# A change to a kernel

A Trainium2 kernel in raw Bass. Each change is traced through the code before it is run; then its result is given, and at the end why.

## The inputs

From the reference program:

~~~python
D_MODEL = 1024
BATCH = 1
SEQ = 512
DEPTH = 1
DEC_BATCH = 1
DEC_SEQ = 64
PAST_LEN = 256
CHUNK = 64
Q_BLOCK = 128
MLA_HEADS = 4
QK_NOPE = 128
QK_ROPE = 64
V_HEAD = 128
Q_LORA = 768
KV_LORA = 256
ROPE_BASE = 10000.0
GMLP_HEADS = 4
GMLP_HEAD_DIM = 128
GMLP_CHUNK = 128
MLA_WIDTH = MLA_HEADS * V_HEAD
GMLP_WIDTH = GMLP_HEADS * GMLP_HEAD_DIM
D_MIX = MLA_WIDTH + GMLP_WIDTH
D_IN = Q_LORA + KV_LORA + QK_ROPE + 2 * GMLP_WIDTH
PEER_HEADS = 8
N_KEYS = 128
N_EXPERTS = N_KEYS * N_KEYS
PEER_TOPK = 16
D_KEY = 256
PEER_BLOCK = 128
DEEPNORM_ALPHA = (2 * DEPTH) ** 0.25
DEEPNORM_BETA = (8 * DEPTH) ** -0.25
EPS = 1e-6
NEG = -1e30
kernel_name = 'hymba_mla_gmlp_peer_deepnorm_stream_step'
_drawn_inputs = setup_inputs
def setup_inputs(seed: int = 0) -> dict:
    key = jax.random.key(seed)
    ks = iter(jax.random.split(key, 40))
    def nrm(shape, s=1.0):
        return jax.random.normal(next(ks), shape, jnp.float32) * s
    L = DEPTH
    D = D_MODEL
    return {
        'x_prompt': nrm((BATCH, SEQ, D)),
        'x_sample': nrm((DEC_BATCH, DEC_SEQ, D)),
        'cache_ckv': nrm((L, DEC_BATCH, PAST_LEN, KV_LORA)),
        'cache_krope': nrm((L, DEC_BATCH, PAST_LEN, QK_ROPE)),
        'c_prompt': nrm((BATCH, D)),
        'c_sample': nrm((DEC_BATCH, D)),
        'ln_in_g': 1.0 + nrm((D,), 0.05),
        'ln_in_b': nrm((D,), 0.02),
        'w_ada': nrm((L, D, 6 * D), 0.2 * D ** -0.5),
        'b_ada': nrm((L, 6 * D), 0.01),
        'w_in': nrm((L, D, D_IN), D ** -0.5),
        'g_q': 1.0 + nrm((L, Q_LORA), 0.05),
        'g_kv': 1.0 + nrm((L, KV_LORA), 0.05),
        'w_uq': nrm((L, Q_LORA, MLA_HEADS * (QK_NOPE + QK_ROPE)), Q_LORA ** -0.5),
        'w_uk': nrm((L, KV_LORA, MLA_HEADS * QK_NOPE), KV_LORA ** -0.5),
        'w_uv': nrm((L, KV_LORA, MLA_HEADS * V_HEAD), DEEPNORM_BETA * KV_LORA ** -0.5),
        'g_v': 1.0 + nrm((L, GMLP_WIDTH), 0.05),
        'b_v': nrm((L, GMLP_WIDTH), 0.02),
        'w_s': nrm((L, GMLP_HEADS, GMLP_CHUNK, GMLP_CHUNK), 0.5 * GMLP_CHUNK ** -0.5),
        'b_s': 1.0 + nrm((L, GMLP_HEADS, GMLP_CHUNK), 0.01),
        'g_out_a': 1.0 + nrm((L, MLA_WIDTH), 0.05),
        'g_out_b': 1.0 + nrm((L, GMLP_WIDTH), 0.05),
        'w_o': nrm((L, D_MIX, D), DEEPNORM_BETA * D_MIX ** -0.5),
        'ln1_g': 1.0 + nrm((L, D), 0.05),
        'ln1_b': nrm((L, D), 0.02),
        'w_pq': nrm((L, D, PEER_HEADS * D_KEY), D ** -0.5),
        'sub_keys': nrm((L, PEER_HEADS, 2, N_KEYS, D_KEY // 2), (D_KEY // 2) ** -0.5),
        'peer_u': nrm((L, N_EXPERTS, D), D ** -0.5),
        'peer_v': nrm((L, N_EXPERTS, D), DEEPNORM_BETA),
        'ln2_g': 1.0 + nrm((L, D), 0.05),
        'ln2_b': nrm((L, D), 0.02),
    }
def setup_inputs(seed=0):
    import zlib
    import numpy as np
    out = dict(_drawn_inputs(seed))
    spreads = {}
    factors = {'b_v': 2.973, 'b_s': 3.676, 'ln2_b': 2.773}
    for name, (base, spread) in spreads.items():
        noise = np.random.default_rng([zlib.crc32(name.encode()), seed]).standard_normal(out[name].shape)
        drawn = base * np.exp(spread * noise) if base else spread * noise
        out[name] = __import__('jax').numpy.asarray(drawn.astype(out[name].dtype))
    for name, factor in factors.items():
        out[name] = (out[name] * factor).astype(out[name].dtype)
    return out
~~~

## The kernel

This version passes the check below. Parts that the changes do not touch are left out, as marked.

~~~python
from contextlib import ExitStack
import concourse.bass as bass
from concourse import mybir
F32 = mybir.dt.float32
F32R = mybir.dt.float32r
U32 = mybir.dt.uint32
ALU = mybir.AluOpType
ACT = mybir.ActivationFunctionType
AX = mybir.AxisListType
P = 128
D = 1024
KD = D // P
SEQ, DEC, PAST = 512, 64, 256
T = SEQ + DEC
# ... lines 15 to 17 left out
NT = len(TILES)
# ... lines 19 to 21 left out
HEADS, NOPE, ROPE, VH = 4, 128, 64, 128
QL, KVL = 768, 256
# ... lines 24 to 34 left out
Z_CKV, Z_KR, Z_GU, Z_GV, Z_N = QK, QK + CK, QK + CK + 1, QK + CK + 1 + GH, QK + CK + 1 + 2 * GH
# ... lines 36 to 38 left out
for _name, _n in VEC_LEN.items():
# ... lines 40 to 47 left out
PTILES = [(0, P), (P, P), (2 * P, P), (3 * P, CHUNK), (T - P, P)]
NPT = len(PTILES)
NDT = 3
ND = NDT * P
HALF, FULL = NDT, NDT + 1
# ... lines 53 to 55 left out
VAR_AT = {c: i + 1 for i, c in enumerate([("centre", FULL), ("var", FULL), ("centre", HALF), ("var", HALF), ("centre", 0), ("var", 0),
# ... lines 57 to 79 left out
CHOSEN = (FULL, HALF, 0, 1, 2)
assert early_by(ND // 4 - 1) == 2 * NGR
GB = 6
RING = 4
ORDER = dict(ada=2 * KD, w_in=Z_KR, w_in2=Z_N - Z_KR, w_uq=6, ada2=8, w_o=1, ada3=4, w_o2=1, ada4=4, w_o3=1, ada5=4,
# ... lines 85 to 97 stand in the diff
GATING_HIGH = (3, GROUP_AT, GROUP_AT + 4, GROUP_AT + 8)
SINGLE = 8
SH1, SC1, GT1, SH2, SC2, GT2 = (KD * i for i in range(6))
def wait(eng, sem, value):
    if not (isinstance(value, int) and value <= 0):
        eng.wait_ge(sem, value)
# ... lines 104 to 117 left out
    def __init__(self, at, i=None, by=0):
        self.at, self.i, self.by = at, i, by
    def __call__(self, times=1, plus=0):
        at = self.at * times + plus
# ... lines 122 to 127 left out
class Chain:
    def __init__(self, eng, sem):
        self.eng, self.sem, self.n = eng, sem, 0
    def __call__(self, ins):
        ins.then_inc(self.sem, 1)
        self.n += 1
        self.eng.wait_ge(self.sem, self.n)
def build(nc, a):
    with ExitStack() as ctx:
        def sem(name):
            return ctx.enter_context(nc.semaphore(name))
        base = 16512
        def at(name, shape, offset, dt=F32):
            return nc.alloc_sbuf_tensor_at(name, shape, dt, offset=base + offset)
        o = 0
        regions = {}
        for name, size in dict(consts=NCONST * 4, vecs=NVEC * 4, ones=512, mod=96 * 4, small=2048, x0=KD * T * 4,
                               hi=KD * T * 4, lo=KD * T * 4, wraw=RING * 4096, wsplit=4 * 4096,
# ... lines 146 to 151 left out
        R = regions
# ... lines 153 to 159 left out
        rstd = at("rstd", [P, NT], R["small"] + 192)
        std = at("std", [P, NT], R["small"] + 224)
        negmax = at("negmax", [P, 32], R["small"] + 256)
# ... lines 163 to 167 left out
        x1_gb = at("x1_gb", [P, 2 * KD], R["small"] + 896)
        fold = at("fold", [P, 2], R["small"] + 960)
        silu_pad = at("silu_pad", [P, KD, 32], R["small"] + 1024)
        x0T = at("x0T", [P, KD, T], R["x0"])
# ... lines 172 to 177 stand in the diff
        x_tok = at("x_tok", [P, NT, D], R["z"])
        val = at("val", [P, VT, HEADS * VH], R["z"])
        r_T = at("r_T", [P, KD, T], R["z"])
        h2T = at("h2T", [P, KD, T], R["z"] + KD * T * 4)
# ... lines 182 to 190 left out
        pq_hi = at("pq_hi", [P, D], R["p"], F32R)
        pq_lo = at("pq_lo", [P, D], R["p"] + 4096, F32R)
        v_tok = at("v_tok", [P, NT, GH * P], R["hi"])
        wsT = at("wsT_sb", [P, GH, P], R["hi"] + 10240)
        bs = at("bs_sb", [P, GH, P], R["hi"] + 12288)
# ... lines 196 to 199 left out
        B = R["z"]
        gt2_main = at("gt2_main", [P, KD, T], R["lo"])
# ... lines 202 to 231 left out
        top_f = at("top_f", [P, NPT, HP, TOPK], B + 94208)
        sel = at("sel", [P, ND], B + 99328)
        h2_half = at("h2_half", [P, D], B + 100864)
        gate_all = at("gate_all", [P, NGR // 2, 4, 3], B + 104960)
        one_i = at("one_i", [P, 4, 4, NK], R["wsplit"])
        one_j = at("one_j", [P, 4, 4, NK], R["wsplit"] + 8192)
        e_hi = at("e_hi", [P, 2, D // 2], B + 105728, F32R)
        e_lo = at("e_lo", [P, 2, D // 2], B + 109824, F32R)
        v_raw = at("v_raw", [P, 3, D], B)
        v_hi = at("v_hi", [P, 2, D], B + 12288, F32R)
        v_lo = at("v_lo", [P, 2, D], B + 20480, F32R)
        ga_hi = at("ga_hi", [P, GROUP, ND], B + 28672, F32R)
        ga_lo = at("ga_lo", [P, GROUP, ND], B + 34816, F32R)
        g_in = at("g_in", [P, 2, NG, GROUP, GS], B + 40960)
        gath = at("gath", [P, GB, D], B + 53248)
        f_full = at("f_full", [P, D], B + 89088)
        f_half = at("f_half", [P, D], B + 93184)
        a_early = at("a_early", [P, 2, ND], B + 97280)
        a_g = at("a_g", [P, 2, ND], B + 105728)
        ga32 = at("ga32", [P, 2, ND], B + 108800)
        act_v = at("act_v", [P, NGR // 2, PER], B + 111872)
        act_g = at("act_g", [P, NGR // 2, PER], B + 112640)
        idx12 = at("idx12", [P, 2, PER], B + 113920, U32)
        act12 = at("act12", [P, 2, PER], B + 114016)
# ... lines 256 to 262 stand in the diff
        perm = consts[:, C_PERM:C_PERM + P]
        cosT = consts[:, C_COS:C_COS + T]
        sinT = consts[:, C_SIN:C_SIN + T]
        iota = consts[:, C_IOTA:C_IOTA + NK]
# ... lines 267 to 273 stand in the diff
        names = """lo_odd silu adaused adaev adat var std xn xT x0e x0o mod h32 hhi hlo whi wlo wused evac sqz rowsA
            cqrow vsum vc2 vvarr vn cqn cqhi cqlo ckvn swap rot gsum gsumev kmm kev vmm vev vtt vte gmm bt sc
            mx ex pn pt pte pv pve rowsB rowr sqa sqb mhi mlo m mean1 rc1 sq1 var1 varr h2 h2hi h2lo smm h2t
# ... lines 277 to 283 stand in the diff
        s_v = [sem(f"v_landed{i}") for i in range(GROUP)]
        s_gi = [sem(f"gates_landed{i}") for i in range(2)]
        s_gw = [sem(f"gates_written{i}") for i in range(2)]
        s_e = [sem(f"early_landed{i}") for i in range(2)]
        s_eo = [sem(f"early_written{i}") for i in range(2)]
        s_er = [sem(f"early_read{i}") for i in range(2)]
# ... lines 290 to 292 left out
        END = {n: SPLIT_AT[n] + ORDER[n] for n in ORDER}
        N_LIN = END["w_pq2"]
        G_PQ = SPLIT_AT["w_pq"]
# ... lines 296 to 298 left out
        MIX = list(range(HEADS, KD)) + list(range(HEADS))
        LACED = range(FIRST["ada2"] // 4, FIRST["ada7"] // 4)
# ... lines 301 to 329 left out
        def _(sp):
            def stream(name, dram):
                width = WIDTH[name] * P
                g0 = RING_AT[name]
# ... lines 334 to 340 stand in the diff
                        wait(sp, s["wlo"], b + (g0 - RING - RING_AT[held] + SPLIT_AT[held] + 1))
                    sp.dma_start(w_raw[:, slot, 0:width], dram[b]).then_inc(s_w[slot], 16)
                in_steps(sp, ORDER[name], RING, load)
# ... lines 344 to 350 stand in the diff
                    if b + 2 < NGR:
                        sp.wait_ge(s["elo"], 2 * b + 2)
                        load_early(b + 2)
                    sp.wait_ge(s["eg"], b + 1)
                    sp.dma_start(early[b], e_out[:, b % 2]).then_inc(s_eo[b % 2], 16)
            def load_early(b):
                sp.dma_start(w_raw[:, 2 + b % 2], a["peer_uT"][GROUP * b + EARLY]).then_inc(s_e[b % 2], 16)
            def load_u(g, par, j):
                wait(sp, s["ulo"], g(EARLY, j + 1 - EARLY))
                sp.dma_start(w_raw[:, j], a["peer_uT"][g(GROUP, j)]).then_inc(s_u[j], 16)
            sp.wait_ge(s["wlo"], N_LIN)
# ... lines 362 to 366 left out
            def load_v(g, e):
                wait(sp, s["vlo"], g(GROUP, e + 1 - GROUP))
                src = a["peer_v"].rearrange("(b p) n -> b p n", p=P)[g(GROUP, e)]
                sp.dma_start(v_slot(e), src).then_inc(s_v[e], 16)
            def opening_weights(s0, s1):
                src = gates.rearrange("s j (b i) t -> b j s (i t)", i=GROUP)[0]
                sp.dma_start(g_in[:, 0, s0:s1].rearrange("p s i t -> p s (i t)"), src[:, s0:s1]).then_inc(s_gi[0], 16)
            def load_weights(g, par):
                wait(sp, s["ga"], g(GROUP, -GROUP))
                src = gates.rearrange("s j (b i) t -> b j s (i t)", i=GROUP)[g()]
                sp.dma_start(g_in[:, par].rearrange("p s i t -> p s (i t)"), src).then_inc(s_gi[par], 16)
                sp.dma_start(a_early[:, par], early[g()]).then_inc(s_er[par], 16)
            for i in range(2):
                sp.wait_ge(s_gw[i], 16 * len(range(i, OPEN, 2)))
            opening_weights(0, OPEN)
            sp.wait_ge(s["chose"], NPT)
            sp.wait_ge(s_eo[0], 16)
            sp.dma_start(a_early[:, 0], early[0]).then_inc(s_er[0], 16)
            sp.wait_ge(s["elo"], 2 * NGR)
            load_u(Step(0), 0, 2)
            for i in range(2):
                sp.wait_ge(s_gw[i], 16 * len(range(i, NG - 1, 2)))
# ... lines 389 to 393 left out
            sp.wait_ge(s_gw[1], 16 * len(range(1, NG, 2)))
            for i in range(2):
                sp.wait_ge(s_eo[i], 16 * len(range(i, NGR, 2)))
            sp.wait_ge(s["sele"], NDT)
            def sp_step(g, par, half, edge=None):
# ... lines 399 to 407 left out
                load_weights(after, 1 - par)
                load_u(after, 1 - par, 2)
                for e in range(3):
# ... lines 411 to 424 stand in the diff
            sp.wait_ge(s["ft"], 1)
            store(1)
            sp.wait_ge(s["y"], 3)
# ... lines 428 to 434 stand in the diff
            def low_parts(name, b0=0, b1=None):
                kk = WIDTH[name]
                for b in range(b0, ORDER[name] if b1 is None else b1):
                    slot, g = (RING_AT[name] + b) % RING, (SPLIT_AT[name] + b) % 2
                    wait(pool, s["wlo"], SPLIT_AT[name] + b)
                    pool.wait_ge(s["whi"], SPLIT_AT[name] + b + 1)
                    nc.gpsimd.tensor_tensor(w_lo[:, g, 0:kk * P], w_raw[:, slot, 0:kk * P],
                                            w_hi[:, g, 0:kk * P].bitcast(F32), ALU.subtract).then_inc(s["wlo"], 1)
            def low_blocks(src, high, n):
                for k in range(1, n, 2):
                    pool.wait_ge(s[high], k + 1)
                    nc.gpsimd.tensor_tensor(act_lo[:, k], src[:, k], act_hi[:, k].bitcast(F32), ALU.subtract).then_inc(s["lo_odd"], 1)
# ... lines 447 to 457 stand in the diff
            low_parts("w_uq", 0, 1)
            low_blocks(tmp, "cqhi", QK)
            low_parts("w_uq", 1)
            pool.wait_ge(s["wused"], END["w_uq"])
            pool.dma_start(wsT[:], a["wsT"]).then_inc(s_gm, 16)
            pool.dma_start(bs[:], a["b_s"].partition_broadcast(P)).then_inc(s_gm, 16)
            pool.wait_ge(s["vte"], NT)
            pool.dma_start(a["new_v"], v_tok[0:DEC, SAMPLE, :]).then_inc(s["out"], 16)
            for t, (t0, n) in enumerate(TILES):
# ... lines 467 to 476 left out
            for name in GATING:
                low_parts(name)
            low_parts("w_o5", 0, 1)
# ... lines 480 to 487 left out
            pool.dma_start(skT[:], a["skT"]).then_inc(s_sk, 16)
            low_parts("w_pq2")
            pool.wait_ge(s_const, 32)
            def offsets(r):
                w = r % 4
                wait(pool, s["gmat"], r - 3)
# ... lines 494 to 518 left out
            for j in range(2):
                pool.wait_ge(s["uhi"], j + 1)
                nc.gpsimd.tensor_tensor(w_lo[:, j], w_raw[:, j], w_hi[:, j].bitcast(F32), ALU.subtract).then_inc(s["ulo"], 1)
# ... lines 522 to 531 left out
                    pool.wait_ge(s["gd"], g(PER, u - GB + 1))
                    if looped:
                        pool.sem_inc(s["group"], 1)
                    gather(table, par, u)
# ... lines 536 to 545 stand in the diff
        @block.tensor
        def _(pe):
            def mm(out, lhsT, rhs, start, stop):
                return nc.tensor.matmul(out, lhsT, rhs, start=start, stop=stop)
            def ada_strip(g, n, bank):
                if n == 0:
                    wait(pe, s["adaev"], g)
                part = max((k for k in FIRST if k.startswith("ada") and FIRST[k] <= 4 * g), key=FIRST.get)
# ... lines 554 to 562 stand in the diff
                for n in range(4 * q, 4 * q + 4):
                    ada_strip(g, n, bank)
            def ada_rows(g, bank=7):
                for q in range(2):
                    ada_quad(g, q, bank)
            def ada_columns(g, out):
                pe.wait_ge(s["adaev"], g + 1)
                for j in range(4):
                    ins = mm(out[:, 2 * j:2 * j + 2], cond[:, j * P:(j + 1) * P], fold[:], True, True)
                ins.then_inc(s["adat"], 1)
            pe.wait_ge(s["silu"], 2)
            def opening_ada(g):
                ada_rows(g)
                if g == 0:
# ... lines 577 to 587 stand in the diff
                for t, (t0, n) in enumerate(TILES):
                    out = ps[:, b0, t0:t0 + n] if t < SAMPLE else ps[:, b0 + 1, 0:DEC]
                    ins = nc.tensor.transpose(out, x_tok[0:n, t, k * P:(k + 1) * P], ident[0:n, 0:n])
                ins.then_inc(s["xT"], 1)
            opening_ada(3)
            def linear(name, ready, behind=None, at={}):
                kk, s0 = WIDTH[name], SPLIT_AT[name]
                def one(b, u):
# ... lines 596 to 600 left out
                    wait(pe, s["evac"], b + s0 - 1)
                    for half, (c0, c1) in enumerate(HALVES):
                        n = 0
                        for k in range(kk):
                            if first and half == 0 and ready == "h":
                                pe.wait_ge(s["hlo"], k + 1)
                            elif first and half == 0 and ready is not None:
                                if k % 2:
                                    pe.wait_ge(s["lo_odd"], ODD[ready] + k // 2 + 1)
                                else:
                                    pe.wait_ge(s[ready + "lo"], k // 2 + 1)
# ... lines 612 to 658 left out
            pe.wait_ge(s_cache, 32)
            pe.wait_ge(s_ukv, 32)
# ... lines 661 to 685 left out
            pe.wait_ge(s_gm, 32)
# ... lines 687 to 751 left out
            def gating_group(n, out, moved):
                tl = n // 4
                if n % 4 == 0:
                    pe.wait_ge(s["wlo"], SPLIT_AT["w_o"] + tl + 1)
                wait(pe, s["gsumev"], moved)
# ... lines 757 to 805 left out
            def sum_residual(b, u):
                pe.wait_ge(s["evac"], b + SPLIT_AT["w_o"] + 1)
# ... lines 808 to 817 left out
            for b in range(KD):
                tl = 4 + b // 2
                if b % 2 == 0:
                    pe.wait_ge(s["wlo"], SPLIT_AT["w_o"] + tl + 1)
                if b == 0:
                    pe.wait_ge(s["gsumev"], 16)
                wait(pe, s["evac"], SPLIT_AT["w_o"] + b - 1)
# ... lines 825 to 834 left out
            def opening_queries():
# ... lines 836 to 838 left out
                for k in range(KD):
                    pe.wait_ge(s["h2lo"], k + 1)
                    c = slice(k * P, (k + 1) * P)
                    for b in range(2):
                        g = G_PQ + b
                        hi, lo = (w_hi[:, g % 2, c], w_lo[:, g % 2, c]) if b else (pq_hi[:, c], pq_lo[:, c])
# ... lines 845 to 866 left out
            def sub_scores(b, u):
                if b == 0:
                    pe.wait_ge(s_sk, 16)
                    pe.wait_ge(s["mod"], 4)
                pe.wait_ge(s["evac"], b + G_PQ + 1)
                wait(pe, s["top1"], b - 1)
# ... lines 873 to 881 left out
            def transpose_choices(t):
                t0, n = PTILES[t]
                pe.wait_ge(s["chose"], CHOSEN.index(t) + 1)
                wait(pe, s["onehot"], (t - 1) * P // 4)
# ... lines 886 to 900 left out
            def early_products(n0, n1):
                for n in range(n0, n1):
# ... lines 903 to 905 left out
                    if h == 0:
                        wait(pe, s["eg"], b - 1)
# ... lines 908 to 919 left out
            for r in range(ND // 4):
# ... lines 921 to 923 left out
                wait(pe, s["gst"], r - 1)
# ... lines 925 to 942 left out
            def activations(g, par, j):
                w = (par + j) % 2
                pe.wait_ge(s["ulo"], g(EARLY, j + 1))
                wait(pe, s["ag"], g(EARLY, j - 1))
# ... lines 947 to 957 left out
            def pe_step(g, par, half, edge=None):
# ... lines 959 to 968 left out
                if edge == "tail":
                    pe.wait_ge(s["var2"], VAR_AT["centre", FULL])
# ... lines 971 to 973 left out
                if edge != "tail":
                    activations(g, par, 2)
                    if edge == "first":
                        pe.wait_ge(s["eg"], NGR)
                        pe.wait_ge(s["chose"], NPT)
# ... lines 979 to 986 left out
        def _(act):
            def f(out, in_, func=ACT.Copy, **kw):
                return nc.scalar.activation(out, in_, func, **kw)
            act.wait_ge(s_vec, 16)
            act.wait_ge(s["silu"], 1)
            f(silu_pad[:, :, 0:2], vecs[:, VEC_AT["c"]:VEC_AT["c"] + 16].rearrange("p (k c) -> p k c", c=2),
              ACT.Silu).then_inc(s["silu"], 1)
            def ada_copy(g, bank=7):
                act.wait_ge(s["adaused"], 4 * g + 4)
                wait(act, s["adat"], g)
                f(cond[:], ps[:, bank, :]).then_inc(s["adaev"], 1)
# ... lines 998 to 1000 left out
                f(x0T[:, k], ps[:, b0:b0 + 2, :].rearrange("p b n -> p (b n)")[:, 0:T], ACT.Identity,
                  bias=vec("ln_in_b", k), scale=vec("ln_in_g", k)).then_inc(s["x0o"], 1)
            f(rowsum[:, 31:32], silu_pad[:, 0, 2:3], ACT.Sqrt)
# ... lines 1004 to 1013 stand in the diff
            def first_high(name):
                s0, g0 = SPLIT_AT[name], RING_AT[name]
                act.wait_ge(s_w[g0 % RING], 16 * (g0 // RING + 1))
                wait(act, s["wused"], s0 - 1)
                f(w_hi[:, s0 % 2, 0:WIDTH[name] * P], w_raw[:, g0 % RING, 0:WIDTH[name] * P]).then_inc(s["whi"], 1)
# ... lines 1019 to 1029 left out
            first_high("w_in")
# ... lines 1031 to 1036 left out
            def linear(name, evacuate, at={}, then=None, done=1):
                kk, s0, g0 = WIDTH[name], SPLIT_AT[name], RING_AT[name]
# ... lines 1039 to 1041 left out
                def one(b, u):
                    slot = (g0 + u) % RING
                    if not (isinstance(b, int) and b < done):
                        act.wait_ge(s_w[slot], loads(b, u))
                        wait(act, s["wused"], b + s0 - 1)
                        f(w_hi[:, (s0 + u) % 2, 0:kk * P], w_raw[:, slot, 0:kk * P]).then_inc(s["whi"], 1)
# ... lines 1048 to 1051 left out
                def out(b, u):
# ... lines 1053 to 1055 left out
                    if evacuate is q_blk:
                        wait(act, s["smm"], b + (s0 - G_PQ - 1))
# ... lines 1058 to 1092 left out
            def token_deviations(n):
                act.wait_ge(s["rowr"], n)
                f(std[:], rstd[:], ACT.Sqrt).then_inc(s["std"], 1)
# ... lines 1096 to 1133 left out
            for i in range(GH, KD):
                mix_high(i)
                if i == GH + 1:
                    act.wait_ge(s_w[(RING_AT["w_o5"] + 1) % RING], 16 * ((RING_AT["w_o5"] + 1) // RING + 1))
                    act.wait_ge(s["wused"], SPLIT_AT["w_o5"])
                    f(w_hi[:, (SPLIT_AT["w_o5"] + 1) % 2], w_raw[:, (RING_AT["w_o5"] + 1) % RING]).then_inc(s["whi"], 1)
            linear("w_o5", None, done=2)
            act.wait_ge(s_w[RING_AT["w_pq"] % RING], 16 * (RING_AT["w_pq"] // RING + 1))
            f(pq_hi[:], w_raw[:, RING_AT["w_pq"] % RING]).then_inc(s["whi"], 1)
            act.wait_ge(s_w[(RING_AT["w_pq"] + 1) % RING], 16 * ((RING_AT["w_pq"] + 1) // RING + 1))
            act.wait_ge(s["wused"], G_PQ)
            f(w_hi[:, (G_PQ + 1) % 2], w_raw[:, (RING_AT["w_pq"] + 1) % RING]).then_inc(s["whi"], 1)
# ... lines 1146 to 1151 left out
            for k in range(KD):
# ... lines 1153 to 1158 left out
                if k == 5:
                    act.wait_ge(s_w[RING_AT["w_pq2"] % RING], 16 * (RING_AT["w_pq2"] // RING + 1))
                    act.wait_ge(s["wused"], G_PQ - 1)
                    f(w_hi[:, G_PQ % 2], w_raw[:, RING_AT["w_pq2"] % RING]).then_inc(s["whi"], 1)
# ... lines 1163 to 1182 left out
            def early_high(n):
# ... lines 1184 to 1186 left out
                wait(act, s["emm"], n - 1)
                f(e_hi[:, h], w_raw[:, 2 + b % 2, h * (D // 2):(h + 1) * (D // 2)]).then_inc(s["ehi"], 1)
            def early_activations(n0, n1):
                for n in range(n0, n1):
# ... lines 1191 to 1202 left out
                    if h == 1:
                        act.wait_ge(s["emm"], n + 1)
                        wait(act, s_eo[b % 2], 16 * (b // 2))
                        f(e_out[:, b % 2], ps[:, b % 2, 0:ND], ACT.Gelu_apprx_tanh).then_inc(s["eg"], 1)
            def u_high(g, par, j):
                w = (par + j) % 2
                act.wait_ge(s_u[j], g(16, 16))
                wait(act, s["amm"], g(EARLY, j - 1))
                f(w_hi[:, w], w_raw[:, j]).then_inc(s["uhi"], 1)
# ... lines 1212 to 1249 left out
            def v_high(g, e):
                act.wait_ge(s_v[e], g(16, 16))
                wait(act, s["fmm"], g(GROUP, e - 1))
                f(v_hi[:, e % 2], v_slot(e)).then_inc(s["vhi"], 1)
            def gelu(g, par, i):
                w = (par + i) % 2
                act.wait_ge(s["amm"], g(EARLY, i + 1))
                wait(act, s["ga"], g(GROUP, (-2, -1, 1)[i]))
                f(a_g[:, w], ps[:, 6 + w, 0:ND], ACT.Gelu_apprx_tanh).then_inc(s["ag"], 1)
            def weighted_high(g, e):
                act.wait_ge(s["ga"], g(GROUP, e + 1))
                wait(act, s["fmm"], g(GROUP, e + 1 - GROUP))
# ... lines 1262 to 1290 left out
            def centred_squares(t):
                i, n = LAST_ORDER.index(t), PTILES[t][1]
                act.wait_ge(s["var2"], VAR_AT["centre", t])
                f(y_sq[0:n], y_tok[0:n, t], ACT.Square, bias=negmax[0:n, i:i + 1],
                  accum_out=rowsum[0:n, i:i + 1]).then_inc(s["std2"], 1)
            def last_deviation(t):
                i, n = LAST_ORDER.index(t), PTILES[t][1]
                act.wait_ge(s["var2"], VAR_AT["var", t])
                f(std[0:n, i:i + 1], rstd[0:n, i:i + 1], ACT.Sqrt).then_inc(s["std2"], 1)
            def normalized(t):
                i, n = LAST_ORDER.index(t), PTILES[t][1]
                act.wait_ge(s["rstd2"], i + 1)
                f(y_tok[0:n, t], y_tok[0:n, t], ACT.Identity, bias=rinv[0:n, i:i + 1],
                  scale=rstd[0:n, i:i + 1]).then_inc(s["yn"], 1)
            for t in (FULL, HALF):
# ... lines 1306 to 1311 stand in the diff
            normalized(0)
            last_deviation(1)
            centred_squares(2)
            last_deviation(2)
        @block.vector
        def _(dve):
            v = nc.vector
            step = Chain(dve, s_dve)
            v.memset(silu_pad[:], 0.0).then_inc(s["silu"], 1)
            v.memset(ones[:], 1.0)
            step(v.memset(meanvar[:], 1.0))
            dve.wait_ge(s_const, 16)
            v.tensor_reduce(fold[:], ident.rearrange("p (q r) -> p r q", r=32)[:, 0:2, :], AX.X, ALU.add).then_inc(s["var"], 1)
            for t, (t0, n) in enumerate(TILES):
# ... lines 1326 to 1329 left out
            v.tensor_scalar(rstd[:], meanvar[:, :, 1], EPS, None, ALU.add).then_inc(s["var"], 1)
            dve.wait_ge(s["std"], 1)
            step(v.reciprocal(rstd[:], std[:]))
            for t, (t0, n) in enumerate(TILES):
                v.tensor_scalar(x_tok[0:n, t], x_tok[0:n, t], meanvar[0:n, t, 0:1], rstd[0:n, t:t + 1],
                                ALU.subtract, ALU.mult).then_inc(s["xn"], 1)
            dve.wait_ge(s_vec, 16)
            for k in range(0, KD, 2):
                dve.wait_ge(s["xT"], k + 1)
                b0 = 1 + 2 * (k % 3)
                v.tensor_scalar(x0T[:, k], ps[:, b0:b0 + 2, :].rearrange("p b n -> p (b n)")[:, 0:T], vec("ln_in_g", k),
                                vec("ln_in_b", k), ALU.mult, ALU.add).then_inc(s["x0e"], 1)
# ... lines 1342 to 1361 left out
            def input_low(k):
                dve.wait_ge(s["hhi"], k + 1)
                v.tensor_tensor(act_lo[:, k], tmp[:, k], act_hi[:, k].bitcast(F32), ALU.subtract).then_inc(s["hlo"], 1)
# ... lines 1365 to 1370 left out
            def linear(name, extra=None, done=1):
                kk, s0, g0 = WIDTH[name], SPLIT_AT[name], RING_AT[name]
                def one(b, u):
                    slot, g = (g0 + u) % RING, (s0 + u) % 2
                    if not (isinstance(b, int) and b < done):
                        wait(dve, s["wlo"], b + s0)
# ... lines 1377 to 1388 left out
            def low_rank_squares(b, u):
                dve.wait_ge(s["evac"], b + 1)
                if isinstance(b, int) and b == 0:
                    dve.wait_ge(s["hlo"], KD)
# ... lines 1393 to 1396 left out
            v.tensor_scalar(row(1), pair(6), 1.0 / KVL, EPS, ALU.mult, ALU.add).then_inc(s["cqrow"], 1)
# ... lines 1398 to 1422 left out
            v.tensor_scalar(row(3), pair(4), 1.0 / (GH * P), EPS, ALU.mult, ALU.add).then_inc(s["vvarr"], 1)
# ... lines 1424 to 1431 left out
            dve.wait_ge(s_const, 32)
# ... lines 1433 to 1437 left out
            v.tensor_tensor(krT[:, NEW:], rows[:, 0, SEQ:T], rows[:, 1, SEQ:T], ALU.add).then_inc(s["rot"], 1)
# ... lines 1439 to 1441 left out
            for j in range(2):
                step(v.tensor_tensor(row(2 + j), pair(4 + 2 * j), sinT.rearrange("p (s h) -> p s h", s=2), ALU.mult))
                step(v.tensor_tensor(rows[:, j], qT[:, HEADS + j], cosT, ALU.mult))
                v.tensor_tensor(qT[:, HEADS + j], rows[:, j], rows[:, 2 + j], ALU.add).then_inc(s["rot"], 1)
            dve.wait_ge(s_gm, 32)
# ... lines 1447 to 1456 left out
            v.tensor_tensor(z[:, Z_GV], z[:, Z_GV], z[:, Z_GV + 1], ALU.add).then_inc(s["sqb"], 1)
# ... lines 1458 to 1470 left out
            def gating_residual(n, bank):
                if n % 4 == 3:
                    dve.wait_ge(s["wused"], SPLIT_AT["w_o"] + n // 4 + 1)
                else:
                    dve.wait_ge(s["gsum"], n // 4 * 3 + n % 4 + 1)
                add_residual(x0T, n // 2, n % 2, bank, P).then_inc(s["gsumev"], 1)
            def token_scales(at, n):
# ... lines 1478 to 1482 left out
                v.tensor_scalar(rstd[:], sums, 1.0 / (HEADS * VH), EPS, ALU.mult, ALU.add).then_inc(s["rowr"], 1)
                dve.wait_ge(s["std"], 4 + n // 2)
                step(v.reciprocal(rstd[:], std[:]))
                v.tensor_tensor(spread[:].rearrange("p (t n) -> p t n", n=P), ident.unsqueeze(1).to_broadcast([P, NT, P]),
                                rstd[:].unsqueeze(2).to_broadcast([P, NT, P]), ALU.mult).then_inc(s["rowr"], 1)
# ... lines 1488 to 1497 left out
            for i, (h, t) in enumerate(units):
# ... lines 1499 to 1507 left out
                v.tensor_scalar(negmax[0:n, i:i + 1], rowmax[0:n, i:i + 1], -SCALE, None, ALU.mult).then_inc(s["mx"], 1)
# ... lines 1509 to 1570 left out
            v.tensor_scalar(row(1), pair(6), 1.0 / D, EPS, ALU.mult, ALU.add).then_inc(s["varr"], 1)
# ... lines 1572 to 1683 left out
            for q in range(NG):
                dve.wait_ge(s["selt"], q // PIECES + 1)
                def rows_of(g, k, w):
                    wait(dve, s["gmat"], g(1, -3))
# ... lines 1688 to 1697 left out
            def u_low(g, par, j):
                w = (par + j) % 2
                dve.wait_ge(s["uhi"], g(EARLY, j + 1))
                v.tensor_tensor(w_lo[:, w], w_raw[:, j], w_hi[:, w].bitcast(F32), ALU.subtract).then_inc(s["ulo"], 1)
            def weighted(g, par, e):
# ... lines 1703 to 1709 left out
                wait(dve, s["gahi"], g(GROUP, e - 1))
                wait(dve, s["galo"], g(GROUP, e - 1))
# ... lines 1712 to 1719 left out
            def slot_op(g, par, half, u):
# ... lines 1721 to 1725 left out
                else:
                    dve.wait_ge(s["gd"], g(PER, u))
                    w = act_g[:, g(1, -(NGR // 2)), u:u + 1]
                    v.scalar_tensor_tensor(f_rows[:], gath[:, u % GB], w, f_rows[:], ALU.mult, ALU.add).then_inc(s["gd"], 1)
# ... lines 1730 to 1784 left out
            def product(t, src):
                n = PTILES[t][1]
                v.tensor_tensor(y_tok[0:n, t].rearrange("p (k d) -> p k d", d=P), src.rearrange("p (k d) -> p k d", d=P),
# ... lines 1788 to 1792 left out
            def residual_sum(t):
# ... lines 1794 to 1797 left out
                step(v.tensor_tensor_reduce(y_tok[0:n, t], y_tok[0:n, t], rest, 1.0, 0.0, ALU.add, ALU.add, meanvar[0:n, i, 0:1]))
                v.tensor_scalar(negmax[0:n, i:i + 1], meanvar[0:n, i, 0:1], -1.0 / D, None, ALU.mult).then_inc(s["var2"], 1)
            def variance(t):
                i, n = LAST_ORDER.index(t), PTILES[t][1]
                dve.wait_ge(s["std2"], STD_AT["square", t])
                v.tensor_scalar(rstd[0:n, i:i + 1], rowsum[0:n, i:i + 1], 1.0 / D, EPS, ALU.mult, ALU.add).then_inc(s["var2"], 1)
            def reciprocal_std(t):
                i, n = LAST_ORDER.index(t), PTILES[t][1]
                dve.wait_ge(s["std2"], STD_AT["std", t])
                step(v.reciprocal(rstd[0:n, i:i + 1], std[0:n, i:i + 1]))
# ... lines 1808 to 1819 stand in the diff
            step(v.tensor_tensor(f_half[0:HB], f_half[0:HB], h2_half[0:HB], ALU.add))
            product(HALF, f_half[0:HB])
            variance(FULL)
            residual_sum(HALF)
# ... lines 1824 to 1827 left out
            variance(HALF)
            dense_product(1)
            reciprocal_std(HALF)
            shift(HALF)
            residual_sum(0)
            dense_product(2)
            variance(0)
            residual_sum(1)
            reciprocal_std(0)
# ... lines 1837 to 1843 stand in the diff
            variance(2)
            last_output(1)
            centred_gain(2)
            reciprocal_std(2)
            last_output(2)
_OUTS = dict(y_prompt=(1, SEQ, D), y_sample=(1, DEC, D), ckv_p=(1, 1, SEQ, KVL), kr_p=(1, 1, SEQ, ROPE),
             ckv_s=(1, 1, DEC, KVL), kr_s=(1, 1, DEC, ROPE), new_v=(1, 1, DEC, GH * P))
def layout(x):
# ... lines 1852 to 1858 left out
    w_in = x["w_in"][0]
    kr = w_in[:, QL + KVL:QL + KVL + ROPE]
    w_in = np.concatenate([w_in[:, :QL + KVL], kr, kr, w_in[:, QL + KVL + ROPE:]], axis=1)
# ... lines 1862 to 1877 left out
    out = dict(
# ... lines 1879 to 1882 left out
        ada=x["w_ada"][0].reshape(4, 2, P, 12, 512).transpose(3, 0, 2, 1, 4).reshape(48, P, D),
        w_in=blocked(w_in), w_uq=blocked(w_uq),
# ... lines 1885 to 1903 left out
~~~

## The check

Each version is built for the chip and then run in the instruction-level simulator with its race detector on. The run must end, and the outputs must be finite and agree with the reference within bounds. A version can fail by a data race, a semaphore race, a deadlock, NaN or inf, wrong values, a read of memory that it has not written, or a refusal by the build. The simulator fills memory that was never written with NaN and refuses most reads of bytes that still belong to an earlier tile.

## Change 1, to the kernel above

~~~diff
--- before.py
+++ after.py
@@ -85,13 +85,15 @@
              w_o4=1, ada6=4, w_o5=4, w_pq=2, ada7=KD, w_pq2=HP - 2)
 def stem(name):
     return name.rstrip("234567")
-RING_AT, SPLIT_AT, FIRST = {}, {}, {}
+ASIDE = (1, 2)
+RING_AT, RING_LEN, SPLIT_AT, FIRST = {}, {}, {}, {}
 _g = 0
 for _name, _n in ORDER.items():
     RING_AT[_name] = _g
+    RING_LEN[_name] = 2 * RING if _name == "ada" else _n
     SPLIT_AT[_name] = sum(ORDER[k] for k in SPLIT_AT if not k.startswith("ada"))
     FIRST[_name] = sum(ORDER[k] for k in FIRST if stem(k) == stem(_name))
-    _g += _n
+    _g += RING_LEN[_name]
 WIDTH = {k: QK if k == "w_uq" else KD for k in ORDER}
 GATING = ("w_o", "w_o2", "w_o3", "w_o4")
 GROUP_AT = 7
@@ -172,6 +174,7 @@
         act_hi = at("act_hi", [P, KD, T], R["hi"], F32R)
         act_lo = at("act_lo", [P, KD, T], R["lo"], F32R)
         w_raw = at("w_raw", [P, RING, D], R["wraw"])
+        ada_in = [at(f"ada_in{i}", [P, 4, D], R[where]) for i, where in enumerate(("lo", "hi"))]
         w_hi = at("w_hi", [P, 2, D], R["wsplit"], F32R)
         w_lo = at("w_lo", [P, 2, D], R["wsplit"] + 8192, F32R)
         z = at("z", [P, Z_N, T], R["z"])
@@ -256,7 +259,6 @@
         def v_slot(e):
             return v_raw[:, e] if e < 3 else w_raw[:, 3]
         y_tok = at("y_tok", [P, NPT, D], B + 53248)
-        y_mid = at("y_mid", [P, 2, D], B + 12288)
         y_sq = at("y_sq", [P, D], B + 40960)
         gb2 = at("gb2", [P, 2, D], B)
         ident = consts[:, C_ID:C_ID + P]
@@ -267,7 +269,7 @@
         def vec(name, k):
             return vecs[:, VEC_AT[name] + k:VEC_AT[name] + k + 1]
         ps = ctx.enter_context(nc.psum_tensor("ps", [P, 8, 512], F32))
-        s_const, s_vec, s_cache, s_ukv, s_gm, s_sk, s_gb = map(sem, "s_const s_vec s_cache s_ukv s_gm s_sk s_gb".split())
+        s_const, s_vec, s_cache, s_ukv, s_gm, s_sk, s_ada1_gb = map(sem, "s_const s_vec s_cache s_ukv s_gm s_sk s_ada1_gb".split())
         s_x = [sem(f"x_landed{i}") for i in range(NT)]
         s_w = [sem(f"w_landed{i}") for i in range(RING)]
         s_dve = sem("own_dve")
@@ -277,7 +279,9 @@
             h2te gd idx act wgt rowt rowte fsub fexp top1 chose selt sele offi onehot gmat gst ehi elo emm eg uhi ulo vhi
             vlo amm ag ga gahi galo fmm dots var2 std2 wsm ax group ft prod yt y yn yg rstd2 out otr ote""".split()
         s = {n: sem("s_" + n) for n in names}
-        s_y = sem("y_written")
+        s_ada2_y = sem("ada2_landed_then_y_written")
+        S_ADA = (s_ada1_gb, s_ada2_y)
+        ADA_LANDED = 4 * 16
         s_moved = sem("sums_moved")
         s_g = [sem(f"rows_landed{i}") for i in range(GB)]
         s_u = [sem(f"u_landed{i}") for i in range(EARLY)]
@@ -334,7 +338,7 @@
                 def load(b, u):
                     slot = (g0 + u) % RING
                     held = name if not isinstance(b, int) or b >= RING else \
-                        next((k for k in ORDER if 0 <= g0 + b - RING - RING_AT[k] < ORDER[k]), "ada")
+                        next((k for k in ORDER if 0 <= g0 + b - RING - RING_AT[k] < RING_LEN[k]), "ada")
                     if held.startswith("ada"):
                         wait(sp, s["adaused"], b + (g0 - RING - RING_AT[held] + FIRST[held] + 1))
                     else:
@@ -344,7 +348,15 @@
             for t, (t0, n) in enumerate(TILES):
                 src = a["x_prompt"][t0:t0 + n] if t < SAMPLE else a["x_sample"]
                 sp.dma_start(x_tok[0:n, t], src).then_inc(s_x[t], 16)
-            for name in ORDER:
+            for g in range(ORDER["ada"] // 4):
+                for j in range(4):
+                    if g in ASIDE:
+                        sp.dma_start(ada_in[g - 1][:, j], a["ada"][4 * g + j]).then_inc(S_ADA[g - 1], 16)
+                    else:
+                        if g:
+                            sp.wait_ge(s["adaused"], j + 1)
+                        sp.dma_start(w_raw[:, j], a["ada"][4 * g + j]).then_inc(s_w[j], 16)
+            for name in list(ORDER)[1:]:
                 stream(name, a[stem(name)][FIRST[name]:])
             def early_blocks(b0, b1):
                 for b in range(b0, b1):
@@ -411,14 +423,14 @@
                     load_v(after, e)
             each_step(sp, sp_step)
             sp.wait_ge(s["vlo"], NB)
-            sp.dma_start(gb2[:, 0], a["ln2_g"].partition_broadcast(P)).then_inc(s_gb, 16)
-            sp.dma_start(gb2[:, 1], a["ln2_b"].partition_broadcast(P)).then_inc(s_gb, 16)
+            sp.dma_start(gb2[:, 0], a["ln2_g"].partition_broadcast(P)).then_inc(s_ada1_gb, 16)
+            sp.dma_start(gb2[:, 1], a["ln2_b"].partition_broadcast(P)).then_inc(s_ada1_gb, 16)
             def store(t):
                 t0, n = PTILES[t]
                 m = min(n, SEQ - t0)
-                sp.dma_start(a["y_prompt"][t0:t0 + m], y_tok[0:m, t]).then_inc(s_y, 16)
+                sp.dma_start(a["y_prompt"][t0:t0 + m], y_tok[0:m, t]).then_inc(s_ada2_y, 16)
                 if m < n:
-                    sp.dma_start(a["y_sample"], y_tok[m:n, t]).then_inc(s_y, 16)
+                    sp.dma_start(a["y_sample"], y_tok[m:n, t]).then_inc(s_ada2_y, 16)
             for i, t in enumerate((FULL, HALF)):
                 sp.wait_ge(s["y"], i + 1)
                 store(t)
@@ -428,7 +440,7 @@
             store(0)
             sp.wait_ge(s["ft"], 2)
             store(2)
-            sp.wait_ge(s_y, 16 * (NPT + 1))
+            sp.wait_ge(s_ada2_y, ADA_LANDED + 16 * (NPT + 1))
             sp.wait_ge(s["out"], 16 * (1 + 2 * NT))
         @block.gpsimd
         def _(pool):
@@ -447,11 +459,11 @@
             pool.dma_start(vecs[:], a["vecs"]).then_inc(s_vec, 16)
             pool.dma_start(consts[:, 0:C_COS], a["consts"][:, 0:C_COS]).then_inc(s_const, 16)
             pool.wait_ge(s_const, 16)
-            pool.wait_ge(s["adaused"], ORDER["ada"])
+            low_parts("w_in", 0, 1)
+            pool.wait_ge(s["hlo"], KD)
             pool.dma_start(consts[:, C_COS:], a["consts"][:, C_COS:]).then_inc(s_const, 16)
             pool.dma_start(ckvT[:, :, SEQ:NEW], a["cacheT"]).then_inc(s_cache, 16)
             pool.dma_start(krT[:, SEQ:NEW], a["krcacheT"]).then_inc(s_cache, 16)
-            low_parts("w_in", 0, 1)
             pool.dma_start(w_uk[:], a["w_uk"]).then_inc(s_ukv, 16)
             pool.dma_start(w_uv[:], a["w_uv"]).then_inc(s_ukv, 16)
             low_parts("w_in2")
@@ -536,10 +548,10 @@
             each_step(pool, pool_step)
             pool.wait_ge(s["gd"], PER * NGR)
             pool.dma_start(h2_half[0:HB], f_half[HB:P]).then_inc(s_moved, 16)
-            pool.wait_ge(s_gb, 32)
+            pool.wait_ge(s_ada1_gb, ADA_LANDED + 32)
             for i, t in enumerate(LAST_ORDER[:3]):
                 n = PTILES[t][1]
-                pool.wait_ge(s["yn"], i + 1)
+                pool.wait_ge(s["yn"], i + 1 + (t == 0))
                 nc.gpsimd.tensor_tensor(y_tok[0:n, t], y_tok[0:n, t], gb2[0:n, 0], ALU.mult).then_inc(s["yg"], 1)
                 pool.wait_ge(s["yg"], i + 1)
                 nc.gpsimd.tensor_tensor(y_tok[0:n, t], y_tok[0:n, t], gb2[0:n, 1], ALU.add).then_inc(s["y"], 1)
@@ -554,9 +566,15 @@
                 j, i = divmod(n, 2)
                 r = RING_AT[part] + 4 * g + j - FIRST[part]
                 strip = slice(32 * (n % 4), 32 * (n % 4) + 32)
-                if i == 0:
+                aside = g in ASIDE
+                if FIRST[part] == 0 and g > max(ASIDE):
+                    r -= 4 * len(ASIDE)
+                if aside and n == 0:
+                    pe.wait_ge(S_ADA[g - 1], ADA_LANDED)
+                if not aside and i == 0:
                     pe.wait_ge(s_w[r % RING], 16 * (r // RING + 1))
-                ins = mm(ps[strip, bank, :], silu_pad[:, n, :], w_raw[:, r % RING, i * 512:(i + 1) * 512], n < 4, n >= 4)
+                rows_in = ada_in[g - 1][:, j] if aside else w_raw[:, r % RING]
+                ins = mm(ps[strip, bank, :], silu_pad[:, n, :], rows_in[:, i * 512:(i + 1) * 512], n < 4, n >= 4)
                 if i == 1:
                     ins.then_inc(s["adaused"], 1)
             def ada_quad(g, q, bank=7):
@@ -577,11 +595,12 @@
                     pe.wait_ge(s["var"], 1)
                 ada_columns(g, ps[:, 0, 8 * g:8 * g + 8])
             opening_ada(0)
+            opening_ada(1)
             pe.wait_ge(s_const, 16)
             pe.wait_ge(s["xn"], NT)
             for k in range(KD):
-                if k in (2, 5):
-                    opening_ada(1 + k // 3)
+                if k == 3:
+                    opening_ada(2)
                 if k >= 3:
                     pe.wait_ge(s["x0o" if (k - 3) % 2 else "x0e"], (k - 3) // 2 + 1)
                 b0 = 1 + 2 * (k % 3)
@@ -1004,10 +1023,10 @@
             act.wait_ge(s["var"], 2)
             f(std[:], rstd[:], ACT.Sqrt).then_inc(s["std"], 1)
             ada_copy(0)
+            ada_copy(1)
             x0_block(1)
-            ada_copy(1)
+            ada_copy(2)
             x0_block(3)
-            ada_copy(2)
             x0_block(5)
             x0_block(7)
             ada_copy(3)
@@ -1306,6 +1325,9 @@
                 centred_squares(t)
                 last_deviation(t)
                 normalized(t)
+            act.wait_ge(s_ada1_gb, ADA_LANDED + 32)
+            act.wait_ge(s["var2"], VAR_AT["centre", HALF])
+            f(ps[:, 6:8, :].rearrange("p b n -> p (b n)"), gb2[:, 0]).then_inc(s["yn"], 1)
             centred_squares(0)
             last_deviation(0)
             centred_squares(1)
@@ -1808,12 +1830,15 @@
             def shift(t):
                 i, n = LAST_ORDER.index(t), PTILES[t][1]
                 v.tensor_tensor(rinv[0:n, i:i + 1], negmax[0:n, i:i + 1], rstd[0:n, i:i + 1], ALU.mult).then_inc(s["rstd2"], 1)
+            def middle(t):
+                return ps[:, 2 * t - 2:2 * t, :].rearrange("p b n -> p (b n)")
             def centred_gain(t):
                 i = LAST_ORDER.index(t)
-                step(v.scalar_tensor_tensor(y_mid[:, t - 1], y_tok[:, t], negmax[:, i:i + 1], gb2[:, 0], ALU.add, ALU.mult))
+                step(v.scalar_tensor_tensor(middle(t), y_tok[:, t], negmax[:, i:i + 1],
+                                            ps[:, 6:8, :].rearrange("p b n -> p (b n)"), ALU.add, ALU.mult))
             def last_output(t):
                 i = LAST_ORDER.index(t)
-                v.scalar_tensor_tensor(y_tok[:, t], y_mid[:, t - 1], rstd[:, i:i + 1], gb2[:, 1],
+                v.scalar_tensor_tensor(y_tok[:, t], middle(t), rstd[:, i:i + 1], gb2[:, 1],
                                        ALU.mult, ALU.add).then_inc(s["ft"], 1)
             residual_sum(FULL)
             dve.wait_ge(s_moved, 16)
@@ -1837,7 +1862,8 @@
             shift(0)
             residual_sum(2)
             variance(1)
-            dve.wait_ge(s_gb, 32)
+            dve.wait_ge(s_ada1_gb, ADA_LANDED + 32)
+            dve.wait_ge(s["yn"], 4)
             dve.wait_ge(s["var2"], VAR_AT["var", 1])
             centred_gain(1)
             reciprocal_std(1)
~~~

### Trace

1. The diff hunk by hunk.
 - Constants: adds `ASIDE` and `RING_LEN`. `RING_LEN["ada"]` becomes 8, and every later `RING_AT` drops by 8.
 - Buffers: `ada_in`, two [P,4,D] tiles over regions `lo` and `hi`. `y_mid` is removed.
 - Semaphores: `s_gb` becomes `s_ada1_gb`, `s_y` becomes `s_ada2_y`, and `ADA_LANDED` is 64.
 - `load`: the search for `held` uses `RING_LEN`.
 - SP start: an explicit loop loads the four opening ada groups, and `stream` runs from `w_in` on.
 - SP end: `gb2` loads and stores use the renamed semaphores.
 - Pool start: the `adaused` wait goes, `low_parts("w_in", 0, 1)` moves up, and a wait on `hlo` is added.
 - Pool end: the `yn` count shifts for tile 0.
 - `ada_strip`: the source is `ada_in` for groups 1 and 2, with r reduced by 8 for group 3.
 - PE opening: group 1 moves before the transposes, group 2 to k == 3.
 - ACT: copies are reordered, and a copy of `gb2[:, 0]` to PSUM banks 6 and 7 is added.
 - DVE: the middle product goes to PSUM banks 0 to 3 and the gain comes from banks 6 and 7.

2. Ring numbers. `ORDER["ada"]` is 16, so there are four groups of four blocks. Groups 0 and 3 use the ring, hence 8 places: group 0 has ring places 0 to 3 and group 3 has 4 to 7. `RING_AT["w_in"]` is therefore 8, slot 0. For group 3, `r = 0 + 12 + j - 0`, less 8, gives 4 + j, and PE waits `s_w[j]` at 32. The first load of slot j brings 16 and group 3's brings 32, so the counts agree. `first_high("w_in")` waits 16*(8//4+1) = 48, the third load of slot 0. That agrees too.

3. Opening loads on SP. Group 0 is issued freely; groups 1 and 2 go to `ada_in` freely. Group 3 waits `adaused` ≥ j + 1, which is PE's completion of group 0 block j, the previous holder of slot j. The reuse of the slot by group 3 is protected.

4. Does the next user of the slot wait for group 3? `stream("w_in", ...)` calls `load(b, u)` with g0 = 8. For b = 0 the slot is 0. `held` looks for `0 <= 8 + 0 - 4 - RING_AT[k] < RING_LEN[k]`: 4 < 8 selects "ada". Then comes
 `wait(sp, s["adaused"], b + (g0 - RING - RING_AT[held] + FIRST[held] + 1))`,
 which is 0 + (8 - 4 - 0 + 0 + 1) = 5. For b = 1, 2, 3 it is 6, 7, 8.

5. What does `adaused` = 5 mean? `ada_strip` increments it when i == 1, for every block, aside or not: `ins.then_inc(s["adaused"], 1)`. PE issues groups 0, 1, 2, 3 in order, so values 1 to 4 are group 0, 5 to 8 group 1, 9 to 12 group 2 and 13 to 16 group 3. Slot 0 holds group 3 block 0, whose read ends at 13. Before the change g0 was 16 and the same expression gave 13. The ring distance now omits eight blocks that the semaphore still counts.

6. Could another wait order it? Lines 334 to 341 of `load` are all printed, and between the wait and `sp.dma_start(w_raw[:, slot, 0:width], dram[b])` nothing else stands. SP's last earlier wait is `adaused` ≥ 4, for group 3 block 3. The helper `in_steps` is left out, but the slot waits are visibly in `load`. PE reaches group 1 right after group 0 (`opening_ada(0)`, `opening_ada(1)`), then needs `s_const`, `xn`, transposes, group 2 at k == 3 and the remaining transposes before `opening_ada(3)`. So the four `w_in` DMAs are released well before group 3's matmuls.

7. Consequences in `w_raw`, slot 0. The DMA of group 3 block 0 and the DMA of `w_in` block 0 write the same bytes, and SP never waits on `s_w[0]` between them. The DMA page of the Trainium skill says two DMAs through one engine are not ordered, and only the completion semaphore orders them. Also, PE's read `w_raw[:, r % RING]` for group 3 has no order against the second write. Both pairs are unordered on every schedule. As to the semaphore, PE's wait of 32 on `s_w[0]` can be met with increments of the `w_in` load mixed in. As to values, the scale part of `mod` would be built from `w_in` rows. Both follow from the same early DMA, and the overlapping write comes before PE's wait.

8. Buffers `lo` and `hi`. Region size is 8*576*4 = 18432 bytes and `ada_in` takes 16384. The later `act_hi` and `act_lo` come from h, which needs `SH1` and `SC1`, columns of all four groups; those reach DVE via `adaev` and `adat`, after the reads. PE waits S_ADA at 64 for four DMAs, the full sum. Other early users of those regions may stand in left-out lines.

9. Opening order for a deadlock. `ada_copy(1)` needs `adaused` 8 and `adat` 1; PE gives both before the transposes. `ada_copy(2)` follows `x0_block(1)`, which needs `xT` 2; PE has issued k = 0 to 2 before group 2. No cycle appears. Pool's `hlo` wait needs DVE `input_low`, which in the printed lines wants only `hhi`.

10. The tail. `s_ada1_gb` reaches 64 + 32 and all three waiters ask for that. `s_ada2_y` ends at 64 + 16*6, since tile 4 stores twice. `yn`: FULL 1, HALF 2, the gain copy 3, tile 0 at 4. Pool asks 4 for t == 0, and DVE asks 4 after `shift(0)` has been issued, so it is reachable. Each `scalar_tensor_tensor` has one tensor input in PSUM, which the PSUM page of the Trainium skill allows, and fp32 writes are legal. Whether banks 0 to 3 are still held by the dense sums depends on `dense_product`, which is left out.

11. Weighing. The tail and the aside buffers show no printed fault. The `w_in` refill waits for 5 to 8 where group 3's reads end at 13 to 16. This is met early, on every schedule. The forecast is a data race on `w_raw`: the `w_in` DMA against group 3's DMA and PE's reads. The semaphore mixture on `s_w` and the wrong values rank behind it.

Verdict before the run: it fails with a data race (chance of passing: 3 in 100).

### Result

The version failed with a data race.

~~~text
RaceCondition: Single-core race (core 0)
WRITE(w_raw_70) without proper synchronization with prior op WRITE(w_raw_70) that updates w_landed0 to 32, but this WRITE only waited on w_landed0 >= 16. Both are SDMA packets (numbered per (queue, engine) ring, over the whole run, in the order their producers registered them): prior is packets on HWDGE queue of SP (qSPDynamicHW) engines 0,1,2,3,4,5,6,7,8,9,10,11,12,13,14,15 (#17 on engine 0); current is packets on HWDGE queue of SP (qSPDynamicHW) engines 0,1,2,3,4,5,6,7,8,9,10,11,12,13,14,15 (#21 on engine 0): same ring (engine 0), but no packet from #17 up to (not including) #21 carries DMB  [cut]
Prior Instruction I-166 :  SP DMACopy wait:S[s_adaused]>=1 out=[dt.float32@w_raw_70_set:[[4096, 128], [1, 1024]]] in=[dt.float32@ada_set+1572864:[[1024, 128], [1, 1024]]] queue=qSPDynamicHW mode=Copy oob_is_err=True cce_op=AluOpType.bypass single_packet=False ant_dge_precooked=True  update:S[w_landed0]+=16
Current Instruction I-174 :  SP DMACopy wait:S[s_adaused]>=5 out=[dt.float32@w_raw_70_set:[[4096, 128], [1, 1024]]] in=[dt.float32@w_in_set:[[1024, 128], [1, 1024]]] queue=qSPDynamicHW mode=Copy oob_is_err=True cce_op=AluOpType.bypass single_packet=False ant_dge_precooked=True  update:S[w_landed0]+=16
~~~

## Trying a fix

Steps 4 to 6 found it: I-174, the first `w_in` load into `w_raw` slot 0, waits `adaused` >= 5, while I-166 (group 3 block 0, `w_landed0` to 32) is consumed at 13. The wait must add the eight blocks kept off the ring. The message is cut after "DMB".

~~~diff
--- before.py
+++ after.py
@@ -341,5 +341,5 @@
                         next((k for k in ORDER if 0 <= g0 + b - RING - RING_AT[k] < RING_LEN[k]), "ada")
                     if held.startswith("ada"):
-                        wait(sp, s["adaused"], b + (g0 - RING - RING_AT[held] + FIRST[held] + 1))
+                        wait(sp, s["adaused"], b + (g0 - RING - RING_AT[held] + FIRST[held] + ORDER[held] - RING_LEN[held] + 1))
                     else:
                         wait(sp, s["wlo"], b + (g0 - RING - RING_AT[held] + SPLIT_AT[held] + 1))
~~~

The four `w_in` loads now wait for 13 to 16, after PE has waited for group 3's 32 on each slot and read it. For every later ada part the added term is zero. PE reaches those counts without `w_in`, so no cycle arises. The remaining risk is a hidden fault in the early use of regions `lo` and `hi`, or of PSUM banks 0 to 3, 6 and 7, whose other users are partly left out. Chance of passing: 80 in 100.

The patched version passed the check.

The pass confirms the cause and the patch cures it: the first four `w_in` loads wait for 13 to 16, the counts the kernel used before the change. No ordering beyond the slot's reuse is added, and groups 1 and 2 still load outside the ring. The risks named for `lo`, `hi` and PSUM did not show in the simulator; the patched version was not run on a chip. No printed place repeats the slip.

## Why change 1 failed

The deciding rule is on the DMA page of the Trainium skill: two DMAs on one engine or queue are not ordered in their writes; only the completion semaphore orders them. Before the change all 16 opening blocks held ring places, so ring distance and `adaused` count agreed and the same expression gave 13. A chip is exposed to the early load too, and slot 0 can also be overwritten before PE reads it (not run).

The trace in hindsight. The forecast was right, and steps 4 and 5 decided it. Recounted, these hold, as do 32 and 48 on `s_w[0]`, `yn` = 4 and six stores.

One phrase in step 7 is too wide: "the scale part of `mod` would be built from `w_in` rows". Group 3 holds columns 1536 to 2047, the upper half of the scale, so only that half is exposed.

The semaphore mixture and wrong values named there come from the same early DMA, and the patched version shows neither. Step 8's other users of `lo` and `hi`, step 9's `x0_block` wait and step 10's banks 0 to 3 rested on left-out lines; the pass settles them for the simulator only.

To carry over. When some blocks of a stream are moved out of a ring while its "used" semaphore still counts them, recompute each refill's wait in that semaphore's count, not in ring places.
